# Sharing the per-tile tail of the RWKV projection stage (decay, key and receptance products) between VectorE and GpSimd

A Trainium2 kernel in raw Bass, reviewed for correctness before it was run.

## The reference

~~~python
import math
import jax, jax.numpy as jnp
from jax import lax
import numpy as np
D_MODEL = 1024
BATCH = 1
SEQ = 512
DEPTH = 4
CHUNK = 64
Q_BLOCK = 128
N_MIXERS = 3
N_ATTN = (DEPTH + 2) // 3
N_RWKV = (DEPTH + 1) // 3
N_POOL = DEPTH // 3
DA_HEADS = 8
DA_HEAD_DIM = D_MODEL // DA_HEADS // 2
ROPE_THETA = 10000.0
QK_EPS = 1e-6
SUBLN_EPS = 1e-5
RW_HEAD_DIM = 64
RW_HEADS = D_MODEL // RW_HEAD_DIM
RW_DECAY_LORA = max(32, int(round(1.8 * D_MODEL ** 0.5 / 32)) * 32)
RW_AAA_LORA = max(32, int(round(1.8 * D_MODEL ** 0.5 / 32)) * 32)
RW_GATE_LORA = max(32, int(round(0.6 * D_MODEL ** 0.8 / 32)) * 32)
RW_LNX_EPS = 64e-5
POOL_WINDOWS = (2, 4, 8, 16)
POOL_GROUP = D_MODEL // len(POOL_WINDOWS)
FFN_HIDDEN = -(-8 * D_MODEL // (3 * 256)) * 256
NORM_EPS = 1e-6
kernel_name = "hybrid_diffattn_rwkv7_pool_trunk"
def rms_norm(x, g, eps=NORM_EPS):
    xf = x.astype(jnp.float32)
    y = xf * lax.rsqrt(jnp.mean(xf * xf, axis=-1, keepdims=True) + eps)
    return (y * g.astype(jnp.float32)).astype(x.dtype)
def rope_tables(T, dim):
    inv = 1.0 / (ROPE_THETA ** (jnp.arange(0, dim, 2, dtype=jnp.float32) / dim))
    ang = jnp.arange(T, dtype=jnp.float32)[:, None] * inv[None, :]
    return jnp.cos(ang), jnp.sin(ang)
def apply_rope(x, cos, sin):
    xf = x.astype(jnp.float32)
    half = xf.shape[-1] // 2
    x1, x2 = xf[..., :half], xf[..., half:]
    out = jnp.concatenate([x1 * cos - x2 * sin, x2 * cos + x1 * sin], axis=-1)
    return out.astype(x.dtype)
def diff_attention(h, w_qkv, w_o, q_gain, k_gain, lam_vec, subln_g, lambda_init):
    B, T, C = h.shape
    H, d = DA_HEADS, DA_HEAD_DIM
    qkv = h @ w_qkv
    q, k, v = jnp.split(qkv, 3, axis=-1)
    q = q.reshape(B, T, 2 * H, d).transpose(0, 2, 1, 3)
    k = k.reshape(B, T, 2 * H, d).transpose(0, 2, 1, 3)
    v = v.reshape(B, T, H, 2 * d).transpose(0, 2, 1, 3)
    q = rms_norm(q, q_gain, QK_EPS)
    k = rms_norm(k, k_gain, QK_EPS)
    cos, sin = rope_tables(T, d)
    q = apply_rope(q, cos, sin)
    k = apply_rope(k, cos, sin)
    lv = lam_vec.astype(jnp.float32)
    lam = jnp.exp(jnp.sum(lv[0] * lv[1])) - jnp.exp(jnp.sum(lv[2] * lv[3])) + lambda_init
    nb = T // Q_BLOCK
    q_blocks = q.reshape(B, 2 * H, nb, Q_BLOCK, d).transpose(2, 0, 1, 3, 4)
    k_chunk = jnp.arange(T) // CHUNK
    scale = d ** -0.5
    neg = jnp.float32(-1e30)
    def block(args):
        qb, bi = args
        s = jnp.einsum('bhqd,bhkd->bhqk', qb, k).astype(jnp.float32) * scale
        q_chunk = (bi * Q_BLOCK + jnp.arange(Q_BLOCK)) // CHUNK
        mask = k_chunk[None, :] <= q_chunk[:, None]
        s = jnp.where(mask[None, None], s, neg)
        p = jax.nn.softmax(s, axis=-1).reshape(B, H, 2, Q_BLOCK, T)
        a = p[:, :, 0] - lam * p[:, :, 1]
        return jnp.einsum('bhqk,bhkd->bhqd', a.astype(v.dtype), v)
    o = lax.map(block, (q_blocks, jnp.arange(nb)))
    o = o.transpose(1, 2, 0, 3, 4).reshape(B, H, T, 2 * d)
    o = rms_norm(o, subln_g, SUBLN_EPS) * jnp.asarray(1.0 - lambda_init, o.dtype)
    o = o.transpose(0, 2, 1, 3).reshape(B, T, C)
    return o @ w_o
def rwkv7_time_mix(h, mix, w_rkv, w_o, w0, w1, w2, a0, a1, a2, g1, g2,
                   k_k, k_a, r_k, lnx_g, lnx_b):
    B, T, C = h.shape
    H, N = RW_HEADS, RW_HEAD_DIM
    f32 = jnp.float32
    h_prev = jnp.pad(h, ((0, 0), (1, 0), (0, 0)))[:, :-1]
    dx = h_prev - h
    xr = h + dx * mix[0]
    xw = h + dx * mix[1]
    xk = h + dx * mix[2]
    xv = h + dx * mix[3]
    xa = h + dx * mix[4]
    xg = h + dx * mix[5]
    r = (xr @ w_rkv[:, :C]).astype(f32)
    k = (xk @ w_rkv[:, C:2 * C]).astype(f32)
    v = (xv @ w_rkv[:, 2 * C:]).astype(f32)
    w_log = -jax.nn.softplus(-(w0.astype(f32) + (jnp.tanh(xw @ w1) @ w2).astype(f32))) - 0.5
    decay = jnp.exp(-jnp.exp(w_log))
    a = jax.nn.sigmoid(a0.astype(f32) + ((xa @ a1) @ a2).astype(f32))
    g = (jax.nn.sigmoid(xg @ g1) @ g2).astype(f32)
    kk = (k * k_k.astype(f32)).reshape(B, T, H, N)
    kk = kk * lax.rsqrt(jnp.maximum(jnp.sum(kk * kk, axis=-1, keepdims=True), 1e-24))
    k = k * (1.0 + (a - 1.0) * k_a.astype(f32))
    def heads_t(z):
        return z.reshape(B, T, H, N).transpose(1, 0, 2, 3)
    a_h = a.reshape(B, T, H, N)
    seq_in = (heads_t(r), heads_t(decay), heads_t(k), heads_t(v),
              (-kk).transpose(1, 0, 2, 3), (kk * a_h).transpose(1, 0, 2, 3))
    def step(S, inp):
        r_t, w_t, k_t, v_t, va_t, vb_t = inp
        sa = jnp.einsum('bhij,bhj->bhi', S, va_t)
        S = S * w_t[:, :, None, :] + sa[..., None] * vb_t[:, :, None, :] + v_t[..., None] * k_t[:, :, None, :]
        y = jnp.einsum('bhij,bhj->bhi', S, r_t)
        return S, y
    S0 = jnp.zeros((B, H, N, N), f32)
    _, y = lax.scan(step, S0, seq_in)
    y = y.transpose(1, 0, 2, 3)
    mu = jnp.mean(y, axis=-1, keepdims=True)
    var = jnp.mean(jnp.square(y - mu), axis=-1, keepdims=True)
    yn = ((y - mu) * lax.rsqrt(var + RW_LNX_EPS)).reshape(B, T, C)
    yn = yn * lnx_g.astype(f32) + lnx_b.astype(f32)
    bonus = jnp.sum(r.reshape(B, T, H, N) * k.reshape(B, T, H, N) * r_k.astype(f32),
                    axis=-1, keepdims=True) * v.reshape(B, T, H, N)
    out = (yn + bonus.reshape(B, T, C)) * g
    return out.astype(h.dtype) @ w_o
def multiscale_pool(h, w_groups, scale):
    B, T, C = h.shape
    hg = h.astype(jnp.float32).reshape(B, T, len(POOL_WINDOWS), POOL_GROUP)
    outs = []
    for gi, win in enumerate(POOL_WINDOWS):
        xg = hg[:, :, gi]
        P = jnp.cumsum(jnp.pad(xg, ((0, 0), (win, 0), (0, 0))), axis=1)
        s = P[:, win:] - P[:, :T]
        cnt = jnp.minimum(jnp.arange(1, T + 1), win).astype(jnp.float32)
        outs.append(s / cnt[None, :, None] - xg)
    dpool = jnp.stack(outs, axis=2).astype(h.dtype)
    y = jnp.einsum('btgi,gio->btgo', dpool, w_groups)
    return y.reshape(B, T, C) * scale
def swiglu(h, w_in, w_out):
    gu = h @ w_in
    gate, up = jnp.split(gu, 2, axis=-1)
    return (jax.nn.silu(gate) * up) @ w_out
def setup_inputs(seed: int = 0) -> dict:
    key = jax.random.key(seed)
    ks = iter(jax.random.split(key, 40))
    C, F = D_MODEL, FFN_HIDDEN
    d = DA_HEAD_DIM
    f32 = jnp.float32
    def nrm(shape, s):
        return jax.random.normal(next(ks), shape, f32) * s
    x = nrm((BATCH, SEQ, C), 1.0)
    mix_norm = 1.0 + nrm((DEPTH, C), 0.05)
    ffn_norm = 1.0 + nrm((DEPTH, C), 0.05)
    ffn_w_in = nrm((DEPTH, C, 2 * F), C ** -0.5)
    ffn_w_out = nrm((DEPTH, F, C), F ** -0.5)
    da_wqkv = nrm((N_ATTN, C, 3 * C), C ** -0.5)
    da_wo = nrm((N_ATTN, C, C), C ** -0.5)
    da_q_gain = 1.0 + nrm((N_ATTN, d), 0.05)
    da_k_gain = 1.0 + nrm((N_ATTN, d), 0.05)
    da_lambda = nrm((N_ATTN, 4, d), 0.1)
    da_subln = 1.0 + nrm((N_ATTN, 2 * d), 0.05)
    rw_mix = jax.random.uniform(next(ks), (N_RWKV, 6, C), f32)
    rw_wrkv = nrm((N_RWKV, C, 3 * C), C ** -0.5)
    rw_wo = nrm((N_RWKV, C, C), C ** -0.5)
    ramp = -7.0 + 5.0 * (jnp.arange(C, dtype=f32) / (C - 1)) ** 0.85 + 0.5
    rw_w0 = ramp[None, :] + nrm((N_RWKV, C), 0.1)
    rw_w1 = nrm((N_RWKV, C, RW_DECAY_LORA), C ** -0.5)
    rw_w2 = nrm((N_RWKV, RW_DECAY_LORA, C), 0.1 * RW_DECAY_LORA ** -0.5)
    rw_a0 = nrm((N_RWKV, C), 0.1)
    rw_a1 = nrm((N_RWKV, C, RW_AAA_LORA), C ** -0.5)
    rw_a2 = nrm((N_RWKV, RW_AAA_LORA, C), RW_AAA_LORA ** -0.5)
    rw_g1 = nrm((N_RWKV, C, RW_GATE_LORA), C ** -0.5)
    rw_g2 = nrm((N_RWKV, RW_GATE_LORA, C), RW_GATE_LORA ** -0.5)
    rw_kk = 0.85 + nrm((N_RWKV, C), 0.05)
    rw_ka = 1.0 + nrm((N_RWKV, C), 0.05)
    rw_rk = nrm((N_RWKV, RW_HEADS, RW_HEAD_DIM), 0.1)
    rw_lnx_g = 1.0 + nrm((N_RWKV, C), 0.05)
    rw_lnx_b = nrm((N_RWKV, C), 0.01)
    pool_w = nrm((N_POOL, len(POOL_WINDOWS), POOL_GROUP, POOL_GROUP), POOL_GROUP ** -0.5)
    pool_scale = 1.0 + nrm((N_POOL, C), 0.1)
    return {
        "x": x, "mix_norm": mix_norm, "ffn_norm": ffn_norm,
        "ffn_w_in": ffn_w_in, "ffn_w_out": ffn_w_out,
        "da_wqkv": da_wqkv, "da_wo": da_wo, "da_q_gain": da_q_gain,
        "da_k_gain": da_k_gain, "da_lambda": da_lambda, "da_subln": da_subln,
        "rw_mix": rw_mix, "rw_wrkv": rw_wrkv, "rw_wo": rw_wo,
        "rw_w0": rw_w0, "rw_w1": rw_w1, "rw_w2": rw_w2,
        "rw_a0": rw_a0, "rw_a1": rw_a1, "rw_a2": rw_a2,
        "rw_g1": rw_g1, "rw_g2": rw_g2, "rw_kk": rw_kk, "rw_ka": rw_ka,
        "rw_rk": rw_rk, "rw_lnx_g": rw_lnx_g, "rw_lnx_b": rw_lnx_b,
        "pool_w": pool_w, "pool_scale": pool_scale,
    }
def reference(x, mix_norm, ffn_norm, ffn_w_in, ffn_w_out,
              da_wqkv, da_wo, da_q_gain, da_k_gain, da_lambda, da_subln,
              rw_mix, rw_wrkv, rw_wo, rw_w0, rw_w1, rw_w2, rw_a0, rw_a1, rw_a2,
              rw_g1, rw_g2, rw_kk, rw_ka, rw_rk, rw_lnx_g, rw_lnx_b,
              pool_w, pool_scale):
    ia = ir = ip = 0
    for layer in range(DEPTH):
        kind = layer % N_MIXERS
        h = rms_norm(x, mix_norm[layer])
        if kind == 0:
            lambda_init = 0.8 - 0.6 * math.exp(-0.3 * layer)
            y = diff_attention(h, da_wqkv[ia], da_wo[ia], da_q_gain[ia], da_k_gain[ia],
                               da_lambda[ia], da_subln[ia], lambda_init)
            ia += 1
        elif kind == 1:
            y = rwkv7_time_mix(h, rw_mix[ir], rw_wrkv[ir], rw_wo[ir], rw_w0[ir], rw_w1[ir], rw_w2[ir],
                               rw_a0[ir], rw_a1[ir], rw_a2[ir], rw_g1[ir], rw_g2[ir],
                               rw_kk[ir], rw_ka[ir], rw_rk[ir], rw_lnx_g[ir], rw_lnx_b[ir])
            ir += 1
        else:
            y = multiscale_pool(h, pool_w[ip], pool_scale[ip])
            ip += 1
        x = x + y
        x = x + swiglu(rms_norm(x, ffn_norm[layer]), ffn_w_in[layer], ffn_w_out[layer])
    return x
_drawn_inputs = setup_inputs
def setup_inputs(seed=0):
    import zlib
    import numpy as np
    out = dict(_drawn_inputs(seed))
    spreads = {}
    factors = {'rw_w1': 8.0, 'rw_w2': 8.0, 'rw_a0': 3.175, 'rw_lnx_b': 8.0}
    for name, (base, spread) in spreads.items():
        noise = np.random.default_rng([zlib.crc32(name.encode()), seed]).standard_normal(out[name].shape)
        drawn = base * np.exp(spread * noise) if base else spread * noise
        out[name] = __import__('jax').numpy.asarray(drawn.astype(out[name].dtype))
    for name, factor in factors.items():
        out[name] = (out[name] * factor).astype(out[name].dtype)
    return out
~~~

## The kernel before

This version passed the check below.

Parts that the change does not touch are left out, as marked.

~~~python
import math
from contextlib import ExitStack
import numpy as np
import concourse.bass as bass
from concourse import mybir
from concourse.alu_op_type import AluOpType as ALU
F32 = mybir.dt.float32
F32R = mybir.dt.float32r
BF16 = mybir.dt.bfloat16
ACT = mybir.ActivationFunctionType
AXIS_X = mybir.AxisListType.X
P = 128
C = 1024
CT = C // P
T = 512
FH = 2816
FT = FH // P
KU = 11
HEADS = 8
D = 64
TB = T // P
RH = 16
CH = 64
NCH = T // CH
LORA = 64
GLORA = 160
NORM_EPS = 1e-6
QK_EPS = 1e-6
SUBLN_EPS = 1e-5
LNX_EPS = 64e-5
PAD = 16
WINDOWS = (2, 4, 8, 16)
EXP_SET = "natural_log_exp_and_others"
SIGMOID_SET = "sigmoid_and_others"
DECAY = math.exp(-0.5)
WARM_CORE = 5
LEVELS = 5
MIXES = ((0, CT), (2, CT), (3, CT), (1, 1), (4, 1), (5, 2))
PAR = {}
NPAR = 0
# ... lines 41 to 58 left out
def plan(layers):
    stages, n = [], dict(unit=0, tile=0, sums=0, norm=0, split=0, hid=0, attn=0, v=0)
    def stage(kind, units=0, width=CT, **more):
        s = dict(kind=kind, index=len(stages), units=units, width=width, **{k + "0": v for k, v in n.items()}, **more)
        n["unit"] += units
        for key, add in {
# ... lines 65 to 71 left out
            "windows": dict(split=CT),
            "rproj": dict(tile=3 * CT + 4, split=CT * len(MIXES), v=CT),
            "scan": dict(split=CT),
        }[kind].items():
            n[key] += add
        stages.append(s)
    stage("sums")
    for layer in layers:
# ... lines 80 to 85 left out
        elif layer % 3 == 1:
            stage("norm", split=False, gain=PAR["mix_norm"] + CT * layer)
            stage("rproj", units=3 * CT + 4, src=("w_rwkv", nth))
            stage("scan")
            stage("out", units=CT, src=("w_ro", nth), k_tiles=CT, reload=True)
        elif layer % 3 == 2:
            stage("norm", split=False, gain=PAR["mix_norm"] + CT * layer)
            stage("windows")
            stage("out", units=CT, width=2, src=("w_pool", nth), k_tiles=2)
        stages[-1]["next_gain"] = PAR["ffn_norm"] + CT * layer
        stage("up", units=2 * FT, src=("w_up", layer))
        stage("down", units=2 * CT, width=KU, src=("w_down", layer), last=layer == layers[-1])
    return stages
def trunk(nc, A, out, layers=(0, 1, 2, 3)):
    stages = plan(layers)
    ctx = ExitStack()
    with ctx:
        base = (nc.sbuf_base + 63) // 64 * 64
        size = nc.sbuf_usable_end - base
        ctx.enter_context(nc.sbuf_tensor("arena", [P, (size - 64) // 4], F32))
        def at(name, shape, dt, offset):
            n = (int(np.prod(shape[1:])) * (2 if dt == BF16 else 4) + 63) // 64 * 64
            assert offset + n <= size - 64, (name, offset + n, size)
            return nc.alloc_sbuf_tensor_at(name, shape, dt, offset=base + offset), offset + n
        x, o = at("x", [P, CT, T], F32, 0)
        raw, o = at("raw", [P, 2, KU, P], F32, o)
# ... lines 112 to 115 left out
        G = o
# ... lines 117 to 142 left out
        pooled, g = at("pooled", [P, CT, T], F32, g)
        ar, g = at("ar", [P, 2, CT, T], F32, G)
        bk, g = at("bk", [P, 2, CT, T], F32, g)
        rv_tok, g = at("rv_tok", [P, TB, C], F32, g)
        g2, g = at("g2", [P, 2, C], F32, g)
# ... lines 148 to 152 left out
        MH = G - 2 * 4 * CT * T
        HN = G + 2 * 4 * FT * T
        so_far, g = at("so_far", [P, 2, NCH, CH + 1], F32, HN)
        undo, g = at("undo", [P, 2, T], F32, g)
        kk, g = at("kk", [P, 2, T], F32, g)
        kp, g = at("kp", [P, 2, T], F32, g)
        sq_r, g = at("sq_r", [P, 2, T], F32, MH)
        rs_r, g = at("rs_r", [P, 2, T], F32, g)
# ... lines 161 to 171 left out
        TM = HN + 4 * CT * (PAD + T) + (4 * NPAR + 63) // 64 * 64 + 3 * 4 * P
# ... lines 173 to 182 left out
        quad = [ctx.enter_context(nc.psum_tensor(f"quad{b}", [P, 2, T], F32)) for b in range(4)]
        bank = [quad[b // 2][:, b % 2, :] for b in range(4)]
        pair = quad[2:]
        x_saved = nc.dram_tensor("x_saved", (P, CT, T), F32, kind="Internal").ap()
        def sem(name):
            return ctx.enter_context(nc.semaphore(name))
# ... lines 189 to 199 left out
        stat_done = sem("stat_done")
        rstd_done = sem("rstd_done")
        h_done = sem("h_done")
        m_hi_done = sem("m_hi_done")
        m_lo_done = sem("m_lo_done")
        silu_done = sem("silu_done")
        hid_done = sem("hid_done")
        hid_hi_done = sem("hid_hi_done")
        hid_lo_done = sem("hid_lo_done")
        act_step = sem("act_step")
        dve_step = sem("dve_step")
        setup_done = sem("setup_done")
        qk_ss = sem("qk_ss")
        qk_sq = sem("qk_sq")
        qk_rs = sem("qk_rs")
        qk_done = sem("qk_done")
        vt_done = sem("vt_done")
        v_done = sem("v_done")
        lam_sum = sem("lam_sum")
        lam_exp = sem("lam_exp")
        s_done = sem("s_done")
        max_done = sem("max_done")
        exp_done = sem("exp_done")
        mix_done = sem("mix_done")
        pt_done = sem("pt_done")
        ptc_done = sem("ptc_done")
        pv_done = sem("pv_done")
        o_done = sem("o_done")
        ors_done = sem("ors_done")
        on_done = sem("on_done")
        ot_done = sem("ot_done")
        og_done = sem("og_done")
        win_done = sem("win_done")
        out_stored = sem("out_stored")
        x_stored = sem("x_stored")
        lora_loaded = sem("lora_loaded")
        shift_done = sem("shift_done")
        blend_done = sem("blend_done")
        lora_done = sem("lora_done")
        sig_done = sem("sig_done")
        cum_done = sem("cum_done")
        decay_done = sem("decay_done")
        kk_ss = sem("kk_ss")
        kk_cl = sem("kk_cl")
        kk_rs = sem("kk_rs")
        prod_done = sem("prod_done")
        coef_done = sem("coef_done")
        tail_done = sem("tail_done")
        ar_staged = sem("ar_staged")
        bk_staged = sem("bk_staged")
        v_staged = sem("v_staged")
        big_done = sem("big_done")
        big_read = sem("big_read")
        bt_done = sem("bt_done")
        bt_read = sem("bt_read")
        mr_done = sem("mr_done")
        mr_read = sem("mr_read")
        inv_ready = sem("inv_ready")
        z_cleared = sem("z_cleared")
        small_passed = sem("small_passed")
        low_done = sem("low_done")
        p_done = sem("p_done")
        p_read = sem("p_read")
        xz_done = sem("xz_done")
        t_done = sem("t_done")
        t_read = sem("t_read")
        u_done = sem("u_done")
        u_read = sem("u_read")
        ds_done = sem("ds_done")
        s_used = sem("s_used")
        s_ready = sem("s_ready")
        y_done = sem("y_done")
        y_read = sem("y_read")
        yc_done = sem("yc_done")
        ysq_done = sem("ysq_done")
        yv_done = sem("yv_done")
        yr_done = sem("yr_done")
        yn_done = sem("yn_done")
        yt_done = sem("yt_done")
        yg_done = sem("yg_done")
        ro_done = sem("ro_done")
        gate_done = sem("gate_done")
        gated = sem("gated")
        block = ctx.enter_context(nc.Block())
        width = [w for s in stages for w in [s["width"]] * s["units"]]
        n_units = len(width)
        def ahead(s, i, units):
            u = s["unit0"] + i * units + 2
            return [width[u + k] if u + k < n_units else None for k in range(units)]
        @block.sync
        def _(sp):
            for k in range(CT // 2):
                sp.dma_start(x[:, 2 * k:2 * k + 2, :], A["x"][:, 2 * k:2 * k + 2, :]).then_inc(x_loaded[k], 16)
            for dst, src in ((par, "par"), (ident, "ident"), (pair_ones, "pair_ones"), (inv_cnt, "inv_cnt")):
                sp.dma_start(dst[:], A[src]).then_inc(const_loaded, 16)
            def load(u, src, k_tiles, slot):
                if not (isinstance(u, int) and u < 2):
                    sp.wait_ge(lo_done, u - 1)
                sp.dma_start(raw[:, slot, 0:k_tiles, :].rearrange("p k n -> p (k n)"), src
                             ).then_inc(raw_loaded[slot], 16)
            for s in stages:
                if not s["units"]:
                    continue
                src, u0 = A[s["src"][0]][s["src"][1]], s["unit0"]
                for k in range(2):
                    load(u0 + k, src[k], s["width"], k)
                if s["kind"] == "qkv":
# ... lines 307 to 310 left out
                    sp.dma_start(lam_row[:], A["lam"][s["nth"]:s["nth"] + 1, :].broadcast_to([P, 4 * D])
                                 ).then_inc(rope_loaded, 16)
                if s["kind"] == "rproj":
                    for k in range(CT // 2):
                        sp.wait_ge(x_loaded[k], 16)
# ... lines 316 to 324 left out
                with sp.Fori(1, s["units"] // 2) as i:
                    for k in range(2):
                        load(i * 2 + (u0 + k), src[i * 2 + k], s["width"], k)
            s = stages[-1]
            for j in range(CT):
                sp.wait_ge(tile_read[j % 2], (s["tile0"] + j) // 2 + 1)
                sp.dma_start(out[j], x[:, j, :]).then_inc(out_stored, 16)
            sp.wait_ge(out_stored, 16 * CT)
        @block.tensor
        def _(pe):
            def unit(u, slot, dst, hi, lo, start, stop, moving_wait=None):
                pe.wait_ge(lo_done, u + 1)
                k_tiles = len(hi)
                for k in range(k_tiles):
                    if moving_wait is not None:
                        pe.wait_ge(m_lo_done, moving_wait + k + 1)
                    nc.tensor.matmul(dst, w_hi[:, slot, k, :], hi[k], start=start and k == 0, stop=False)
# ... lines 342 to 353 left out
            pe.wait_ge(const_loaded, 64)
            for s in stages:
                kind, r0 = s["kind"], s["tile0"] // 2
                if kind == "norm":
# ... lines 358 to 478 left out
                elif kind == "down":
                    pe.wait_ge(hid_lo_done, s["hid0"])
                    with pe.Fori(0, CT // 2) as i:
                        for k in range(2):
                            pe.wait_ge(tile_read[k], i + r0)
                            for half in range(2):
                                unit(i * 4 + (s["unit0"] + 2 * k + half), half, bank[k],
                                     [hid_hi[:, half * KU + j, :] for j in range(KU)],
                                     [hid_lo[:, half * KU + j, :] for j in range(KU)], half == 0, half == 1)
                elif kind == "rproj":
                    operand = ((m_hi, m_lo), (second_hi, second_lo))
                    def transpose_rv(n, slot):
# ... lines 491 to 533 left out
                    for j in range(CT):
                        pe.wait_ge(decay_done, j + 1)
                        if j >= 2:
                            pe.wait_ge(kk_cl, j - 1)
# ... lines 538 to 545 left out
                elif kind == "scan":
# ... lines 547 to 567 left out
                    def scan_pair(i, first):
# ... lines 569 to 598 left out
                        for level in range(LEVELS):
                            pe.wait_ge(low_done, i * LEVELS + (level + 1))
                            for half in range(2):
                                wait_before_small(inv_ready, i * (1 + 2 * LEVELS) + (1 + (2 * (level - 1) + half + 1 if level else 0)))
                                if not first and level == LEVELS - 2:
                                    transpose_y(i - 1, half)
                                if not first and level == LEVELS - 1:
                                    transpose_bonus(i - 1, half)
                                for c, e, j in blocks(half):
# ... lines 608 to 621 left out
                        pe.wait_ge(inv_ready, (i + 1) * (1 + 2 * LEVELS))
                        if not first:
                            pe.wait_ge(ro_done, i * 2)
                        for c in range(2):
# ... lines 626 to 684 left out
                    for j in range(CT):
# ... lines 686 to 689 left out
                        nc.tensor.matmul(bank[2 + j % 2], g2[0:GLORA - P, 1, j * P:(j + 1) * P], z_g[0:GLORA - P, 1, :],
                                         start=False, stop=True).then_inc(gate_done, 1)
        @block.scalar
        def _(act):
            st = Steps(act, act_step)
            def hi_ahead(s, i, units, k, k_tiles):
                if k_tiles is None:
                    return
                u = s["unit0"] + k
                act.wait_ge(unit_used, i * units + (u + 1))
# ... lines 700 to 705 left out
            act.wait_ge(setup_done, 1)
            for s in stages:
                kind, r0 = s["kind"], s["tile0"] // 2
                if kind == "sums":
# ... lines 710 to 725 left out
                elif kind == "qkv":
                    q0, v0 = 2 * CT * s["attn0"], s["v0"]
                    def take(i, k):
                        act.wait_ge(unit_used, i * 2 + (s["unit0"] + k + 1))
                        if not isinstance(i, int):
                            act.wait_ge(qk_done, i * 2 + (q0 + k - 1))
                        nc.scalar.activation(sq[:, k, :], bank[k], ACT.Square).then_inc(qk_sq, 1)
# ... lines 733 to 813 left out
                elif kind in ("out", "down"):
                    per, next_norm = s["units"] // CT, s["norm0"]
                    def residual(i, k, widths, final=False):
                        for e in range(per - final):
                            hi_ahead(s, i, 2 * per, per * k + e, widths[per * k + e])
                        if final and "next_gain" in s:
                            act.wait_ge(unit_used, s["unit0"] + s["units"])
                            for j in range(CT - 1):
                                act.wait_ge(h_done, CT * next_norm + j + 1)
                                nc.scalar.copy(m_hi[:, j, :], hn[:, j, PAD:]).then_inc(m_hi_done, 1)
                        if not s.get("last"):
                            act.wait_ge(tile_read[k], i + (r0 + 1))
                            square_tile(s, i, k)
# ... lines 827 to 833 left out
                elif kind == "up":
# ... lines 835 to 851 left out
                    act.preload_act_table_set(EXP_SET)
                elif kind == "rproj":
                    v0 = s["v0"]
                    operand = (m_hi, second_hi)
# ... lines 856 to 858 left out
                    for k in range(CT):
                        blend_hi(0, k // 2, k % 2)
                    for q, dst in ((0, ar), (1, bk)):
                        for i in st.loop(0, 4, 0):
                            for k in range(2):
# ... lines 864 to 890 left out
                    for j in range(CT):
                        act.wait_ge(lora_done, j + 1)
                        for b, (dst, name) in enumerate(((ar, "w0"), (bk, "a0"))):
                            nc.scalar.activation(dst[:, 0, j, :], quad[j % 2][:, b, :], ACT.Sigmoid,
                                                 bias=par[:, PAR[name] + j:PAR[name] + j + 1]).then_inc(sig_done, 1)
                    act.preload_act_table_set(EXP_SET)
                    for j in range(CT):
                        p = j % 2
                        act.wait_ge(cum_done, j + 1)
                        if j >= 2:
                            act.wait_ge(tail_done, j - 1)
                        chunks = ar[:, 0, j, :].rearrange("p (c t) -> p c t", t=CH)
                        nc.scalar.activation(so_far[:, p, :, 1:], chunks, ACT.Exp, scale=-DECAY)
                        nc.scalar.activation(undo[:, p, :], ar[:, 0, j, :], ACT.Exp, scale=DECAY)
                        nc.scalar.activation(sq_r[:, p, :], bk[:, 1, j, :], ACT.Square,
                                             scale=par[:, PAR["k_k"] + j:PAR["k_k"] + j + 1]).then_inc(decay_done, 1)
                        act.wait_ge(kk_cl, j + 1)
                        st.done(nc.scalar.activation(rs_r[:, p, :], rs_r[:, p, :], ACT.Ln, scale=2.0 ** 24))
                        nc.scalar.activation(rs_r[:, p, :], rs_r[:, p, :], ACT.Exp, scale=-0.5,
                                             bias=par[:, PAR["ln2_12"]:PAR["ln2_12"] + 1]).then_inc(kk_rs, 1)
                elif kind == "scan":
                    act.wait_ge(kk_rs, CT)
                    act.wait_ge(tail_done, CT)
                    def squares(b):
                        act.wait_ge(yc_done, b + 1)
# ... lines 916 to 922 left out
                    def affine(b, half):
                        act.wait_ge(yt_done, b * 4 + (half + 1))
                        for j in range(4 * half, 4 * half + 4):
                            lg, lb = PAR["lnx_g"] + j, PAR["lnx_b"] + j
                            nc.scalar.activation(ar[:, 0, j, bass.ds(b * P, P)],
                                                 quad[half][:, (j % 4) // 2, T // 2 + (j % 2) * P:T // 2 + (j % 2 + 1) * P],
                                                 ACT.Identity, scale=par[:, lg:lg + 1],
                                                 bias=par[:, lb:lb + 1]).then_inc(yg_done, 1)
                    def scan_pair(i, first):
                        for c in range(2):
                            for q in range(2):
                                nc.scalar.copy(ar_s[:, :, c, q, :],
                                               ar[:, q, :, bass.ds(i * P + c * CH, CH)]).then_inc(ar_staged, 1)
                        act.wait_ge(bt_done, i * 2 + 1)
                        nc.scalar.copy(bk_t[:, 0, :, :], quad[3][:].rearrange("p b (j n) -> p (b j) n", n=P)
                                       ).then_inc(bt_read, 1)
                        act.wait_ge(mr_done, i + 1)
                        nc.scalar.copy(m_raw[:], quad[2][:].rearrange("p e (j n) -> p e j n", n=CH)).then_inc(mr_read, 1)
                        act.wait_ge(bt_done, i * 2 + 2)
                        nc.scalar.copy(bk_t[:, 1, :, :], quad[3][:].rearrange("p b (j n) -> p (b j) n", n=P)
                                       ).then_inc(bt_read, 1)
                        for n in range(2 * LEVELS):
                            half = n % 2
                            act.wait_ge(p_done, i * (2 * LEVELS) + (n + 1))
                            if n >= 2:
                                act.wait_ge(xz_done, i * (2 * LEVELS) + (n - 1))
                            nc.scalar.copy(half_p[:, :, 4 * half:4 * half + 4, :],
                                           quad[half][:, :, 0:4 * CH].rearrange("p e (j n) -> p e j n", n=CH)
                                           ).then_inc(p_read, 1)
                            if not first and n == 1:
                                squares(i - 1)
                            if not first and n == 3:
                                deviation(i - 1)
                            if not first and n // 2 == LEVELS - 2:
                                affine(i - 1, half)
                        nc.scalar.copy(uv[0][64:, :], rv_tok[0:64, i, :]).then_inc(v_staged, 1)
                        act.wait_ge(low_done, i * LEVELS + LEVELS)
                        nc.scalar.copy(uv[1][64:, :], rv_tok[64:, i, :]).then_inc(v_staged, 1)
                        for c in range(2):
                            rc = slice(64 * c, 64 * c + 64)
                            for half in range(2):
                                act.wait_ge(t_done, i * 4 + (2 * c + half + 1))
                                nc.scalar.copy(t_sb[rc, 4 * half:4 * half + 4, :],
                                               quad[3][rc, half, :].rearrange("p (j n) -> p j n", n=P)).then_inc(t_read, 1)
                            for half in range(2):
                                act.wait_ge(y_done, i * 4 + (2 * c + half + 1))
                                nc.scalar.copy(y_tok[rc, half * T:(half + 1) * T], quad[1][rc, half, :]).then_inc(y_read, 1)
                    scan_pair(0, True)
                    with act.Fori(1, NCH // 2) as i:
                        scan_pair(i, False)
                    last_pair = NCH // 2 - 1
                    squares(last_pair)
                    deviation(last_pair)
                    affine(last_pair, 0)
                    affine(last_pair, 1)
                    for k in range(CT):
                        act.wait_ge(gated, k + 1)
                        nc.scalar.copy(m_hi[:, k, :], hn[:, k, PAD:]).then_inc(m_hi_done, 1)
                elif kind == "windows":
                    for k in range(CT):
                        act.wait_ge(win_done, k + 1)
                        nc.scalar.copy(m_hi[:, k, :], pooled[:, k, :]).then_inc(m_hi_done, 1)
        @block.vector
        def _(dve):
            st = Steps(dve, dve_step)
            tt, ts, stt = nc.vector.tensor_tensor, nc.vector.tensor_scalar, nc.vector.scalar_tensor_tensor
            def lo_ahead(s, i, units, k, k_tiles):
                if k_tiles is None:
                    return
                dve.wait_ge(hi_done, i * units + (s["unit0"] + k + 3))
                tt(w_lo[:, k % 2, 0:k_tiles, :], raw[:, k % 2, 0:k_tiles, :],
                   w_hi[:, k % 2, 0:k_tiles, :].bitcast(F32), ALU.subtract).then_inc(lo_done, 1)
            def clear_sums():
                nc.vector.memset(sq[:, 1, :], 0.0).then_inc(sq_done, 1)
                nc.vector.memset(acc[:], 0.0).then_inc(acc_done, 1)
            def add_squares(s, i, k):
                dve.wait_ge(sq_done, i * 2 + (9 * s["sums0"] + k + 1))
                dve.wait_ge(acc_done, i * 2 + (10 * s["sums0"] + k + 1))
                tt(acc[:], acc[:], sq[:, (k + 1) % 2, :], ALU.add).then_inc(acc_done, 1)
            def split_lo(src, j, count):
                dve.wait_ge(m_hi_done, count + 1)
                tt(m_lo[:, j, :], src, m_hi[:, j, :].bitcast(F32), ALU.subtract).then_inc(m_lo_done, 1)
            st.done(nc.vector.memset(ones[:], 1.0))
            st.done(nc.vector.memset(mask_rows[0:1, 0:CH], -1e30))
            st.done(nc.vector.memset(mask_rows[0:1, CH:P], 0.0))
            st.done(nc.vector.memset(mask_cols[:], 1.0))
            nc.vector.memset(hn[:, :, 0:PAD], 0.0).then_inc(setup_done, 1)
            dve.wait_ge(setup_done, 1)
            for s in stages:
                kind, r0 = s["kind"], s["tile0"] // 2
                if kind == "sums":
                    clear_sums()
                    for i in st.loop(0, CT // 2, 0):
                        for k in range(2):
                            add_squares(s, i, k)
                    add_squares(s, CT // 2, 0)
                    dve.wait_ge(const_loaded, 64)
                    for k in range(2):
                        dve.wait_ge(hi_done, k + 1)
                        tt(w_lo[:, k, 0:width[k], :], raw[:, k, 0:width[k], :], w_hi[:, k, 0:width[k], :].bitcast(F32),
                           ALU.subtract).then_inc(lo_done, 1)
                elif kind == "norm":
                    dve.wait_ge(rstd_done, s["norm0"] + 1)
                    for k in range(CT + 1):
                        if k < CT:
                            stt(hn[:, k, PAD:], x[:, k, :], par[:, s["gain"] + k:s["gain"] + k + 1], tmp[:, 1, :],
                                ALU.mult, ALU.mult).then_inc(h_done, 1)
                        if k and s["split"]:
                            split_lo(hn[:, k - 1, PAD:], k - 1, s["split0"] + k - 1)
                elif kind == "qkv":
# ... lines 1033 to 1130 left out
                elif kind in ("out", "down"):
                    per = s["units"] // CT
                    pooling = s["src"][0] == "w_pool"
                    def residual(i, k, widths, final=False):
# ... lines 1135 to 1144 left out
                        if "next_gain" in s:
                            dve.wait_ge(tile_read[k], i + (r0 + 1))
                            ts(hn[:, i * 2 + k, PAD:], xj, par[:, bass.ds(i * 2 + (s["next_gain"] + k), 1)], None,
                               ALU.mult).then_inc(h_done, 1)
                        if not final:
                            lo_ahead(s, i, 2 * per, per * k + per - 1, widths[per * k + per - 1])
                        elif "next_gain" in s:
                            for j in range(CT - 1):
                                split_lo(hn[:, j, PAD:], j, s["split0"] + j)
                        if not s.get("last"):
                            add_squares(s, i, k)
                    if not s.get("last"):
                        clear_sums()
                    for i in st.loop(0, CT // 2 - 1, 0):
# ... lines 1159 to 1161 left out
                    for k in range(2):
                        residual(CT // 2 - 1, k, widths, k == 1)
                    if not s.get("last"):
                        add_squares(s, CT // 2, 0)
                    lo_ahead(s, CT // 2 - 1, 2 * per, 2 * per - 1, widths[2 * per - 1])
# ... lines 1167 to 1188 left out
                elif kind == "rproj":
# ... lines 1190 to 1222 left out
                            for k in range(2):
                                lo_ahead(s, i + 4 * q, 2, k, CT)
                                dve.wait_ge(unit_used, i * 2 + (s["unit0"] + CT * q + k + 1))
                                dve.wait_ge(m_lo_done, i * 2 + (b0 + CT * (q + 1) + k))
                                blend(q + 1, i, k)
                                blend_lo(q + 1, i, k)
                                if q == 2:
                                    v_put(i * 2 + k, k)
                    st.done(nc.vector.memset(z_wa[LORA:, 0, :], 0.0))
                    nc.vector.memset(z_wa[0:LORA, 1, :], 0.0).then_inc(z_cleared, 1)
                    blend_all(4)
                    lo_ahead(s, 12, 2, 0, CT)
                    dve.wait_ge(unit_used, s["unit0"] + 3 * CT + 1)
                    blend_all(5)
                    for i, k in ((12, 1), (13, 0), (13, 1)):
                        lo_ahead(s, i, 2, k, CT)
                    st.done(nc.vector.memset(so_far[:, :, :, 0:1], 1.0))
                    dve.wait_ge(lora_loaded, 64)
                    st.done(nc.vector.memset(tmp[:, 5, :], 1.0))
                    st.done(nc.vector.memset(tmp[:, 5, 0:T:CH], 0.0))
                    def col(name, j):
                        return par[:, PAR[name] + j:PAR[name] + j + 1]
                    def chunked(ap):
                        return ap.rearrange("p (c t) -> p c t", t=CH)
                    for j in range(CT + 1):
                        if j < CT:
                            p = j % 2
                            dve.wait_ge(sig_done, 2 * j + 2)
                            if j >= 2:
                                dve.wait_ge(tail_done, j - 1)
                            nc.vector.tensor_tensor_scan(ar[:, 0, j, :], tmp[:, 5, :], ar[:, 0, j, :], 0.0,
                                                         ALU.mult, ALU.add).then_inc(cum_done, 1)
                        if j == 0:
                            continue
                        j, p = j - 1, (j - 1) % 2
                        dve.wait_ge(kk_ss, j + 1)
                        ts(rs_r[:, p, :], bank[2 + p], 1e-24, None, ALU.max).then_inc(kk_cl, 1)
                        st.done(ts(kp[:, p, :], bk[:, 0, j, :], -1.0, col("k_a", j), ALU.add, ALU.mult))
                        st.done(stt(kp[:, p, :], kp[:, p, :], 1.0, bk[:, 1, j, :], ALU.add, ALU.mult))
                        if j >= 2:
                            dve.wait_ge(coef_done, j - 1)
                        stt(tmp[:, 3 + p, :], ar[:, 1, j, :], col("r_k", j), kp[:, p, :], ALU.mult,
                            ALU.mult).then_inc(prod_done, 1)
                        dve.wait_ge(prod_done, j + 1)
                        dve.wait_ge(decay_done, j + 1)
                        dve.wait_ge(kk_rs, j + 1)
                        st.done(stt(kk[:, p, :], bk[:, 1, j, :], col("k_k", j), rs_r[:, p, :], ALU.mult, ALU.mult))
                        st.done(tt(bk[:, 1, j, :], kp[:, p, :], undo[:, p, :], ALU.mult))
                        st.done(tt(chunked(ar[:, 1, j, :]), chunked(ar[:, 1, j, :]), so_far[:, p, :, 1:], ALU.mult))
                        st.done(nc.vector.tensor_copy(last_decay[:, j, :], so_far[:, p, :, CH]))
                        st.done(stt(chunked(ar[:, 0, j, :]), chunked(kk[:, p, :]), -1.0, so_far[:, p, :, 0:CH],
                                    ALU.mult, ALU.mult))
                        st.done(tt(kk[:, p, :], kk[:, p, :], bk[:, 0, j, :], ALU.mult))
                        tt(bk[:, 0, j, :], kk[:, p, :], undo[:, p, :], ALU.mult).then_inc(tail_done, 1)
                        dve.wait_ge(tail_done, j + 1)
                    dve.wait_ge(coef_done, CT)
                    st.done(nc.vector.tensor_copy(coef[:].rearrange("p b h -> p (b h)"), quad[2][:, 0, 0:TB * RH]))
                elif kind == "scan":
                    def flat(t):
                        return t[:].rearrange("p a j c -> p (a j c)")
                    def over_heads(ap, rows=P):
                        return ap.unsqueeze(1).broadcast_to([rows, RH, CH])
                    def by_head(t):
                        return t.rearrange("p a j c -> p (a j) c")
                    nc.vector.memset(state[:], 0.0).then_inc(s_ready, 2)
                    dve.wait_ge(s_ready, 2)
                    yh = y_tok[:].rearrange("p (h n) -> p h n", n=CH)
                    def center(b):
                        dve.wait_ge(y_read, b * 4 + 4)
                        st.done(nc.vector.reduce_sum(tiny[:, 0:16], yh, AXIS_X))
                        st.done(ts(tiny[:, 0:16], tiny[:, 0:16], 1.0 / CH, None, ALU.mult))
                        tt(yh, yh, tiny[:, 0:16].unsqueeze(2).broadcast_to([P, RH, CH]), ALU.subtract).then_inc(yc_done, 1)
                        tt(uv0[:].rearrange("p (h n) -> p h n", n=CH), rv_tok[:, b, :].rearrange("p (h n) -> p h n", n=CH),
                           coef[:, b, :].unsqueeze(2).broadcast_to([P, RH, CH]), ALU.mult).then_inc(yn_done, 1)
                    def spread(b):
                        dve.wait_ge(ysq_done, b + 1)
                        nc.vector.reduce_sum(tiny[:, 16:32], t_sb[:].rearrange("p j (h n) -> p (j h) n", n=CH),
                                             AXIS_X).then_inc(yv_done, 1)
                    def scale_y(b):
                        dve.wait_ge(yr_done, b * 2 + 2)
                        tt(yh, yh, tiny[:, 16:32].unsqueeze(2).broadcast_to([P, RH, CH]), ALU.mult).then_inc(yn_done, 1)
                    def add_bonus(b, half):
                        dve.wait_ge(yt_done, b * 4 + (half + 3))
                        dve.wait_ge(yg_done, b * CT + (4 * half + 4))
                        for e in range(2):
                            y_2 = ar[:, 0, 4 * half + 2 * e:4 * half + 2 * e + 2, bass.ds(b * P, P)]
                            ins = tt(y_2, y_2, quad[half][:, e, T // 2:].rearrange("p (j n) -> p j n", n=P), ALU.add)
                            if e == 0:
                                st.done(ins)
                        ins.then_inc(ro_done, 1)
                        dve.wait_ge(ro_done, b * 2 + (half + 1))
                    def scan_pair(i, first):
                        for c in range(2):
                            for q in range(2):
                                nc.vector.tensor_copy(bk_s[:, :, c, q, :],
                                                      bk[:, q, :, bass.ds(i * P + c * CH, CH)]).then_inc(bk_staged, 1)
                        def mask_lower(level):
                            tt(by_head(lower[:]), by_head(m_raw[:]), over_heads(scan_masks[:, 1 + level, :]),
                               ALU.mult).then_inc(low_done, 1)
                        for c in range(2):
                            dve.wait_ge(big_done, i * 2 + (c + 1))
                            for e in range(2):
# ... lines 1325 to 1333 left out
                        for level in range(LEVELS):
                            if level < LEVELS - 1:
                                dve.wait_ge(p_done, i * (2 * LEVELS) + (2 * level + 2))
                                mask_lower(level + 1)
                            if not first:
                                if level == 0:
                                    center(i - 1)
# ... lines 1341 to 1389 left out
                    for k in range(CT + 1):
                        if k < CT:
                            dve.wait_ge(gate_done, k + 1)
                            tt(hn[:, k, PAD:], ar[:, 0, k, :], bank[2 + k % 2], ALU.mult).then_inc(gated, 1)
                        if k:
                            split_lo(hn[:, k - 1, PAD:], k - 1, s["split0"] + k - 1)
# ... lines 1396 to 1418 left out
def constants():
# ... lines 1420 to 1428 left out
    wide = np.tile(np.concatenate([row < column, row <= column], axis=1), (2, 1)).astype(np.float32)
    return {
        "cos": np.tile(cos, (P // half, 1)),
        "sin": np.tile(np.concatenate([-sin, sin]), (P // D, 1)),
# ... lines 1433 to 1435 left out
        "inv_cnt": np.tile(np.float32(1.0) / np.arange(1, PAD + 1, dtype=np.float32), (P, 1)),
    }
def units_of(w):
    k, n = w.shape
    return np.ascontiguousarray(w.reshape(k // P, P, n // P, P).transpose(2, 1, 0, 3)).reshape(n // P, P, -1)
def layout(i):
    tiles = lambda v: v.reshape(-1, P).T
# ... lines 1443 to 1453 left out
    gains = [np.tile(np.tile(g[n], P // D)[:, None], (1, CT)) for n in range(2)
# ... lines 1455 to 1461 left out
    def padded(w, before, width):
        out = np.zeros((C, width), np.float32)
        out[:, before:before + w.shape[1]] = w
        return out
    g2 = np.zeros((2 * P, C), np.float32)
    g2[:GLORA] = i["rw_g2"][0]
    rwkv = np.concatenate([i["rw_wrkv"][0], padded(i["rw_w1"][0], 0, P), padded(i["rw_a1"][0], LORA, P),
                           padded(i["rw_g1"][0], 0, 2 * P)], axis=1)
    return {
        "w_rwkv": units_of(rwkv)[None],
        "w_ro": units_of(i["rw_wo"][0])[None],
# ... lines 1473 to 1484 left out
def kernel(**inputs):
# ... lines 1486 to 1489 left out
    A = {n: nc.dram_tensor(n, a.shape, mybir.dt.from_np(a.dtype), kind="ExternalInput").ap() for n, a in arrays.items()}
    out = nc.dram_tensor("out", (CT, P, T), F32, kind="ExternalOutput").ap()
    trunk(nc, A, out)
    got = run_bass_kernel_spmd(nc, [arrays], core_ids=[0]).results[0]["out"]
    return np.ascontiguousarray(got.reshape(C, T).T)[None]
~~~

## The change

In the last loop of the `rproj` stage, three elementwise products per channel tile move from VectorE to a new GpSimd program: `kp * undo`, `r * so_far` and `kk * undo`. VectorE signals `kka_done` once `kk` holds its final value for the tile. GpSimd then does the three multiplies and raises `tail_done`, which the existing waits already use to guard the two-slot buffers. A wait for all eight tails before the scan stage takes the place of VectorE's wait on its own tail.

~~~diff
--- before.py
+++ after.py
@@ -243,8 +243,9 @@
         kk_cl = sem("kk_cl")
         kk_rs = sem("kk_rs")
         prod_done = sem("prod_done")
         coef_done = sem("coef_done")
+        kka_done = sem("kka_done")
         tail_done = sem("tail_done")
         ar_staged = sem("ar_staged")
         bk_staged = sem("bk_staged")
         v_staged = sem("v_staged")
@@ -981,8 +982,21 @@
                 elif kind == "windows":
                     for k in range(CT):
                         act.wait_ge(win_done, k + 1)
                         nc.scalar.copy(m_hi[:, k, :], pooled[:, k, :]).then_inc(m_hi_done, 1)
+        @block.gpsimd
+        def _(pool):
+            if not any(s["kind"] == "rproj" for s in stages):
+                return
+            mult = nc.gpsimd.tensor_tensor
+            for j in range(CT):
+                p = j % 2
+                pool.wait_ge(kka_done, j + 1)
+                pool.wait_ge(decay_done, j + 1)
+                mult(bk[:, 1, j, :], kp[:, p, :], undo[:, p, :], ALU.mult)
+                mult(ar[:, 1, j, :].rearrange("p (c t) -> p c t", t=CH), ar[:, 1, j, :].rearrange("p (c t) -> p c t", t=CH),
+                     so_far[:, p, :, 1:], ALU.mult)
+                mult(bk[:, 0, j, :], kk[:, p, :], undo[:, p, :], ALU.mult).then_inc(tail_done, 1)
         @block.vector
         def _(dve):
             st = Steps(dve, dve_step)
             tt, ts, stt = nc.vector.tensor_tensor, nc.vector.tensor_scalar, nc.vector.scalar_tensor_tensor
@@ -1266,16 +1280,14 @@
                         dve.wait_ge(prod_done, j + 1)
                         dve.wait_ge(decay_done, j + 1)
                         dve.wait_ge(kk_rs, j + 1)
                         st.done(stt(kk[:, p, :], bk[:, 1, j, :], col("k_k", j), rs_r[:, p, :], ALU.mult, ALU.mult))
-                        st.done(tt(bk[:, 1, j, :], kp[:, p, :], undo[:, p, :], ALU.mult))
-                        st.done(tt(chunked(ar[:, 1, j, :]), chunked(ar[:, 1, j, :]), so_far[:, p, :, 1:], ALU.mult))
                         st.done(nc.vector.tensor_copy(last_decay[:, j, :], so_far[:, p, :, CH]))
                         st.done(stt(chunked(ar[:, 0, j, :]), chunked(kk[:, p, :]), -1.0, so_far[:, p, :, 0:CH],
                                     ALU.mult, ALU.mult))
-                        st.done(tt(kk[:, p, :], kk[:, p, :], bk[:, 0, j, :], ALU.mult))
-                        tt(bk[:, 0, j, :], kk[:, p, :], undo[:, p, :], ALU.mult).then_inc(tail_done, 1)
-                        dve.wait_ge(tail_done, j + 1)
+                        tt(kk[:, p, :], kk[:, p, :], bk[:, 0, j, :], ALU.mult).then_inc(kka_done, 1)
+                        dve.wait_ge(kka_done, j + 1)
+                    dve.wait_ge(tail_done, CT)
                     dve.wait_ge(coef_done, CT)
                     st.done(nc.vector.tensor_copy(coef[:].rearrange("p b h -> p (b h)"), quad[2][:, 0, 0:TB * RH]))
                 elif kind == "scan":
                     def flat(t):
~~~

## The check

The check is the build for the chip, then a run in the instruction-level simulator with its race detector on. The run must end, and the outputs must be finite and agree with the reference within bounds. The ways it can end:

A. it passes
B. a data race: two accesses to the same memory (SBUF, PSUM or DRAM) that nothing orders, a PSUM bank conflict among them
C. a semaphore race: a wait that different increments can meet, or an increment or clear that is not ordered with a wait and can change what the wait sees
D. deadlock or hang: instructions wait on each other for ever, whether the build finds the cycle, the simulator stops, or the run times out
E. NaN or inf turns up in an output or on the way
F. wrong values: finite, but they differ from the reference by more than the check allows
G. a read of memory that was never written or still holds another tile's data, or an access out of bounds
H. the build refuses the kernel: no space, an operand or instruction that the hardware rules do not allow, or a check of the builder such as low-precision accumulation
I. the chip stops the program with an error

## The review, before the run

**Increments and waits.** `kka_done` is raised once per tile by VectorE, eight in all. GpSimd waits for `j + 1` over j = 0..7. `tail_done` now has one producer, GpSimd, also eight in all. The default layers contain one `rproj` stage, so both counts start at 0 and no `Fori` offsets are involved.

**Deadlock.** VectorE at outer trip J (2..7) waits `tail_done >= J-1`, so tile J-2 must have finished on GpSimd.
- That tile needs `kka_done >= J-1`, raised at the end of outer trip J-1.
- It also needs `decay_done >= J-1`, which VectorE itself waited for on that trip.
- ScalarE at tile j needs `cum_done >= j+1` and `tail_done >= j-1`, both produced earlier.
- `kk_cl` comes from VectorE's next trip, which needs no tail later than that of tile j-1.

There is no cycle. The tail wait sits at the top of the next trip, so little overlap is gained, but that is only speed.

**Two-slot buffers (the doubtful place).** `kp[p]` and `kk[p]` are rewritten by VectorE at inner tile j, and GpSimd must have finished tile j-2.
- At outer trip J = j+1 the wait gives tiles 0..j-1 finished, which is more than enough.
- The last trip, J = 8, skips the `if j < CT` branch and so has no tail wait. Its inner tile is 7, slot 1, last used by tile 5.
- Trip J = 7 waited for `tail_done >= 6`, which covers tile 5.
- GpSimd may still be on tile 6 then, but that is slot 0 and columns `[.., 6, :]` of `ar` and `bk`, all disjoint from tile 7.

ScalarE overwrites `so_far[p]` and `undo[p]` at tile j after `act.wait_ge(tail_done, j - 1)`, so GpSimd has finished tile j-2. VectorE's own reads of that tile precede its `kka_done`, and so its `tail_done`.

**In-place outputs.**
- `bk[:, 1, j, :]` is read by VectorE for `kp` and `kk` before `kka_done`, and by ScalarE's `Square`, which raises `decay_done`. GpSimd waits on both.
- `ar[:, 1, j, :]` is read by the `tmp` product, waited through `prod_done` before `kka_done`.
- `bk[:, 0, j, :]` is last read by the VectorE multiply that raises `kka_done`.

**Order on GpSimd.** The three multiplies have no waits between them, and only the third increments. None reads what another writes, and outputs of different tiles are disjoint. The Trainium skill's GPSIMD Engine Reference warns that cores are not ordered against each other across consecutive Pool instructions. That warning is about data crossing cores, and these operations stay in their own partitions. An instruction completes when all eight cores are done, and each core runs its share in order, so the third completion covers the first two. ScalarE already relies on the same pattern, with `so_far` and `undo` covered by the increment on `sq_r`.

**Consumers.** The scan stage stages `ar` on ScalarE after `act.wait_ge(tail_done, CT)`. VectorE stages `bk` after the new `dve.wait_ge(tail_done, CT)`. Scratch that reuses `kp`, `kk` or `undo` in the scan is written by these two engines behind those waits.

**VectorE against itself.** The remaining operations keep `st.done`. The last multiply is waited through `dve.wait_ge(kka_done, j + 1)`.

**Shapes and legality.** Operands are float32 SBUF from partition 0. The middle multiply is `[128, 8, 64]` on all sides, with `so_far[:, p, :, 1:]` at row step 65. Nothing touches PSUM, which GpSimd could not reach. One more semaphore on roughly a hundred is under the 256 on the core, of which some are reserved.

**Numerics.** The same three fp32 products use the same final operands; `kk` is multiplied by `a` before GpSimd reads it. `so_far` columns 1.. and `undo` are written before `decay_done`.

Least trust goes to the reliance on one increment covering three GpSimd multiplies, in case the detector treats that engine more strictly.

Chances: A 89, B 4, C 1, D 1, E 0.5, F 1, G 0.5, H 2.5, I 0.5.

Forecast: A

## The result

The version passed the check.

## Which parts matter

Each of these was run through the same check:

- the change without its part at lines 985 to 985 (from `@block.vector`) of the kernel before: deadlocked ("DeadlockException: Deadlock detected! / simulate(): machine quiescent with 28 timeline(s) still parked — deadlock: /   core 0 I-11210: parked on SemWait { wait: SyncWait { sync_type: semaphore, id: 164, ant_name: Some("tail_done"), wait_mode: sem_ge_imm, wait_value: Some(1), wait_reg: None }, receive_overhead_ns: 7 }")
- the change without its part at lines 1275 to 1277 (from `st.done(tt(kk[:, p, :], kk[:, p, :], bk[:, 0, j, :], ALU.mult))`) of the kernel before: deadlocked ("DeadlockException: Deadlock detected! / simulate(): machine quiescent with 5 timeline(s) still parked — deadlock: /   core 0 I-13922: parked on SemWait { wait: SyncWait { sync_type: semaphore, id: 97, ant_name: Some("barrier_Pool_Activation_PE_DVE_SP_release"), wait_mode: sem_ge_imm, wait_value: Some(1), wait_reg: None }, receive_overhead_ns: 4 }")

## Why

The change moves three multiplies to GpSimd. It passes because the handshake in each direction is complete, and the operands of all three are in their final state when `kka_done` is raised.

**Inputs before GpSimd starts.** `kk` is multiplied by `bk[:, 0, j, :]` in the very instruction that carries `.then_inc(kka_done, 1)`. Everything VectorE reads earlier is behind it: `bk[:, 1, j, :]` for `kp` and `kk`, and `ar[:, 1, j, :]` for the `prod_done` product. `undo` and `so_far` come from ScalarE under `decay_done`, which GpSimd also waits for with `pool.wait_ge(decay_done, j + 1)`. Raising `kka_done` one operation earlier would let GpSimd read `kk` without its factor `a`; not run.

**Two-slot buffers.** VectorE's outer trip J, from 2 to 7, waits for `tail_done >= J-1`, so tiles 0 to J-2 are finished. That trip's inner tile is J-1, so GpSimd is idle before VectorE rewrites `kp` or `kk`. Trips 0 and 1 have no earlier tile to wait for. The last trip, J = 8, has no such wait either, because its `if j < CT` branch is skipped. Its inner tile 7 uses slot 1, last held by tile 5. Trip 7 waited for `tail_done >= 6`, which covers tile 5. GpSimd may still be on tile 6, in slot 0 and other columns of `ar` and `bk`. With one slot in place of two, tile 7 could overwrite `kp` and `kk` under tile 6; not run.

**Before the scan.** ScalarE already has `act.wait_ge(tail_done, CT)`. VectorE gains `dve.wait_ge(tail_done, CT)`, since its `bk_s` copies read what GpSimd writes. `coef_done` comes from a product made before `kka_done`, so no printed line lets it cover tile 7's GpSimd work. A version without only this wait was not run.

**The GpSimd program is needed.** Without it, nothing raises `tail_done`, and the run stopped on a wait for value 1. In the printed code that waiter is VectorE at outer trip 2, where `dve.wait_ge(tail_done, j - 1)` stands before the scan that raises `cum_done`. ScalarE's trip 2 waits for that `cum_done >= 3` first, so it cannot yet be at its own `tail_done` wait.

**The `kka_done` producer is needed.** With the old lines 1275 to 1277 kept, VectorE raises `tail_done` itself, and nothing raises `kka_done`. GpSimd stands at its first wait, `pool.wait_ge(kka_done, j + 1)`, before its end of program. The message shows a wait on the release of a barrier of all five engines. That fits the other engines having run on to a barrier which GpSimd never reaches, though the message names only that one wait.

**Not settled.** No run removes, on its own, the final `tail_done` wait (the second partial run dropped it together with the `kka_done` producer), the `decay_done` wait on GpSimd, or the deletion of VectorE's two earlier multiplies. The `decay_done` wait looks redundant, because VectorE waits for the same count before `kka_done`; whether the race detector would accept its absence is not run. The passing run does confirm that one increment on the third multiply is accepted as covering all three. Nothing shown says whether the change makes the kernel faster.

## On a chip

The Trainium skill's GPSIMD Engine Reference says the eight cores do not wait for each other between consecutive Pool instructions, while each core takes its own share in order; these multiplies stay within their own partitions, so that hazard does not apply. The page ties an instruction's completion to its own writes having landed and does not state outright that a later completion covers an earlier instruction's writes, so the single increment on the third multiply rests on per-core order and on the simulator pass. Nothing shown is a chip run.

## The review in hindsight

The forecast was right. The deciding step was the count at the last outer trip: "Trip J = 7 waited for `tail_done >= 6`, which covers tile 5", with tile 6 left in the other slot. That is the only trip where VectorE can rewrite `kp` and `kk` while GpSimd is still working, so it was the right place to put numbers. The deadlock paragraph also put the waits in an order that the first partial run agrees with; the message of the second names only the barrier.

One step was looser than it sounds: "so the third completion covers the first two" was drawn from per-core order, not from a statement on the page about landed writes. The review did name this as the place of least trust. The pass shows that the check accepts it, and no more than that.

## What to carry to other kernels

When work moves to another engine, check both directions of the handshake: a signal raised after the last instruction that writes the inputs or touches the bytes the moved work overwrites, and a completion signal that every later reader of the results and every later writer of the same buffers is ordered behind, by its own wait or through an engine that waited. Both partial runs here, each with one side of the handshake missing, ended in deadlock. Then count the loop's last trips by hand, because a wait inside a guarded branch such as `if j < CT` is absent there.
